# A change to a kernel

A Trainium2 kernel in raw Bass. Each change is traced through the code before it is run; then its result is given, and at the end why.

## The inputs

From the reference program:

~~~python
D_MODEL = 1024
BATCH = 1
SEQ = 1024
DEPTH = 2
A_HEADS = 8
A_HEAD_DIM = 64
A_WIDTH = A_HEADS * A_HEAD_DIM
IDX_HEADS = 8
IDX_DIM = 64
TOPK_MAX = 256
Q_BLOCK = 128
REL_BUCKETS = 32
REL_MAX_DIST = 128
B_HEADS = 4
B_KEY_DIM = 64
B_VAL_DIM = 128
B_KEY_WIDTH = B_HEADS * B_KEY_DIM
B_VAL_WIDTH = B_HEADS * B_VAL_DIM
GATE_RANK = 16
GATE_NORMALIZER = 16.0
GLA_CHUNK = 64
LRU_WIDTH = D_MODEL
LRU_BLOCKS = 4
LRU_BLOCK_DIM = LRU_WIDTH // LRU_BLOCKS
CONV_WIDTH = 4
LRU_C = 8.0
EPS = 1e-6
N_EVEN = (DEPTH + 1) // 2
N_ODD = DEPTH // 2
EVEN_SPLIT_SIZES = (
    A_WIDTH, A_WIDTH, A_WIDTH, A_WIDTH,
    IDX_HEADS * IDX_DIM, IDX_DIM, IDX_HEADS,
    B_KEY_WIDTH, B_KEY_WIDTH, B_VAL_WIDTH,
    B_VAL_WIDTH, GATE_RANK,
)
EVEN_IN = sum(EVEN_SPLIT_SIZES)
MIX_WIDTH_EVEN = A_WIDTH + B_VAL_WIDTH
kernel_name = "hybrid_dsa_gla_rglru_sandwich"
_drawn_inputs = setup_inputs
def setup_inputs(seed: int = 0) -> dict:
    key = jax.random.key(seed)
    ks = jax.random.split(key, 20)
    f32 = jnp.float32
    def nrm(k, shape, scale):
        return jax.random.normal(k, shape, f32) * scale
    u = jax.random.uniform(ks[16], (N_ODD, LRU_WIDTH), f32, 0.9, 0.999)
    a0 = u ** (1.0 / LRU_C)
    return {
        'x': nrm(ks[0], (BATCH, SEQ, D_MODEL), 1.0),
        'rel_bias': nrm(ks[1], (REL_BUCKETS, A_HEADS), 0.2),
        'pre_norm': 1.0 + nrm(ks[2], (DEPTH, D_MODEL), 0.05),
        'post_norm': 1.0 + nrm(ks[3], (DEPTH, D_MODEL), 0.05),
        'even_w_in': nrm(ks[4], (N_EVEN, D_MODEL, EVEN_IN), D_MODEL ** -0.5),
        'even_gate_w2': nrm(ks[5], (N_EVEN, GATE_RANK, B_KEY_WIDTH), GATE_RANK ** -0.5),
        'even_gate_b2': nrm(ks[6], (N_EVEN, B_KEY_WIDTH), 0.1),
        'even_w_out': nrm(ks[7], (N_EVEN, MIX_WIDTH_EVEN, D_MODEL), MIX_WIDTH_EVEN ** -0.5),
        'odd_w_in': nrm(ks[8], (N_ODD, D_MODEL, 2 * LRU_WIDTH), D_MODEL ** -0.5),
        'odd_conv_w': nrm(ks[9], (N_ODD, CONV_WIDTH, LRU_WIDTH), CONV_WIDTH ** -0.5),
        'odd_conv_b': nrm(ks[10], (N_ODD, LRU_WIDTH), 0.02),
        'odd_w_a': nrm(ks[11], (N_ODD, LRU_BLOCKS, LRU_BLOCK_DIM, LRU_BLOCK_DIM), LRU_BLOCK_DIM ** -0.5),
        'odd_b_a': nrm(ks[12], (N_ODD, LRU_WIDTH), 0.02),
        'odd_w_x': nrm(ks[13], (N_ODD, LRU_BLOCKS, LRU_BLOCK_DIM, LRU_BLOCK_DIM), LRU_BLOCK_DIM ** -0.5),
        'odd_b_x': nrm(ks[14], (N_ODD, LRU_WIDTH), 0.02),
        'odd_lambda': jnp.log(a0) - jnp.log1p(-a0),
        'odd_w_out': nrm(ks[15], (N_ODD, LRU_WIDTH, D_MODEL), LRU_WIDTH ** -0.5),
    }
def setup_inputs(seed=0):
    import zlib
    import numpy as np
    out = dict(_drawn_inputs(seed))
    spreads = {}
    factors = {'rel_bias': 3.087, 'odd_b_a': 22.387, 'odd_b_x': 8.0}
    for name, (base, spread) in spreads.items():
        noise = np.random.default_rng([zlib.crc32(name.encode()), seed]).standard_normal(out[name].shape)
        drawn = base * np.exp(spread * noise) if base else spread * noise
        out[name] = __import__('jax').numpy.asarray(drawn.astype(out[name].dtype))
    for name, factor in factors.items():
        out[name] = (out[name] * factor).astype(out[name].dtype)
    return out
~~~

## The kernel

This version passes the check below. Parts that the changes do not touch are left out, as marked.

~~~python
from contextlib import ExitStack, contextmanager
from itertools import zip_longest
import numpy as np
import concourse.bass as bass
from concourse import mybir
F32 = mybir.dt.float32
F32R = mybir.dt.float32r
BF16 = mybir.dt.bfloat16
I32 = mybir.dt.int32
ALU = mybir.AluOpType
ACT = mybir.ActivationFunctionType
P = 128
T = 1024
D = 1024
NT = T // P
KD = D // P
HALF = 512
A_HEADS, A_DIM = 8, 64
PAIRS = A_HEADS // 2
TOPK = 256
B_HEADS, B_KEY, B_VAL = 4, 64, 128
CHUNK = 64
NCH = T // CHUNK
RANK = 16
BUCKETS, MAX_DIST = 32, 128
NEAR = 2 * P
LRU_BLOCKS = 4
EPS = 1e-6
LRU_C = 8.0
NEG = -3.0e38
AQ, AK, AV, AG = 0, 512, 1024, 1536
# ... lines 32 to 37 left out
LOGIT_SCALE = (A_DIM ** -0.5, 1.0)
# ... lines 39 to 42 left out
        self.sem, self.n = sem, 0
    def __call__(self, ins, by=1):
# ... lines 45 to 48 left out
def rounds(eng, count, *per_round):
    bases = [t.n for t, _ in per_round]
    with eng.Fori(0, count) as i:
        for (t, step), base in zip(per_round, bases):
            t.n = base + i * step
        yield i
    for (t, step), base in zip(per_round, bases):
        t.n = base + count * step
def build(nc, x, rel_bias, pre_norm, post_norm, even_w_in, even_gate_w2, gate_b2, even_w_out,
          odd_w_in, odd_channels, odd_w_a, odd_w_x, odd_w_out, near_buckets, out):
    ctx = ExitStack()
    KB = 1024
    BASE = 16512
    R0, R1, R2, R3 = BASE, BASE + 64 * KB, BASE + 128 * KB, BASE + 168 * KB
    R4 = R3 + 39424
    def at(name, shape, dt, offset):
        return nc.alloc_sbuf_tensor_at(name, shape, dt, offset=offset)
    def dram(name, shape):
        return nc.dram_tensor(name, shape, F32).ap()
    def sem(name):
        return ctx.enter_context(nc.semaphore(name))
    hH = at("hH", [P, KD, T], F32R, R0)
    hL = at("hL", [P, KD, T], F32R, R0 + 32 * KB)
    woH = at("woH", [P, KD, D], F32R, R0)
    woL = at("woL", [P, KD, D], F32R, R0 + 32 * KB)
    y = at("y", [P, KD, T], F32, R0)
    xc = at("xc", [P, 2, T], F32, R0 + 32 * KB)
    xcH = at("xcH", [P, 2, T], F32R, R0 + 40 * KB)
    xcL = at("xcL", [P, 2, T], F32R, R0 + 48 * KB)
    raw = at("raw", [P, 2, KD, P], F32, R2)
    raw_row = at("raw_row", [P, 2, D], F32, R2)
    wH = at("wH", [P, 4, KD, P], F32R, R2 + 8 * KB)
    wL = at("wL", [P, 4, KD, P], F32R, R2 + 24 * KB)
# ... lines 82 to 146 left out
    mixT = at("mixT", [P, KD, T], F32, R1 + 16 * KB)
    g_back = at("g_back", [P, NT, B_HEADS * B_VAL], F32, R3)
    gt = at("gt", [P, 2, T], F32, R2 + 16 * KB)
    sg = at("sg", [P, 2, T], F32, R2 + 32 * KB)
    msH = at("msH", [P, 2, KD, P], F32R, R2 + 16 * KB)
    msL = at("msL", [P, 2, KD, P], F32R, R2 + 32 * KB)
    xt1 = at("xt1", [P, 2, D], F32, R3)
    tmp1 = at("tmp1", [P, 2, D], F32, R3 + 8 * KB)
    hn1 = at("hn1", [P, 2, D], F32, R3 + 16 * KB)
    junk2 = at("junk2", [P, D], BF16, R3 + 24 * KB)
    wpre1 = at("wpre1", [P, D], F32, R3 + 26 * KB)
# ... lines 158 to 179 stand in the diff
    ssq, rms, rstd = small[:, 2:10], small[:, 10:18], small[:, 18:26]
    mx, nmx, lsum, rl = small[:, 176:180], small[:, 180:184], small[:, 30:34], small[:, 172:176]
    b2 = small[:, 34:36]
# ... lines 183 to 185 left out
    conv_w = small[:, 68:100].rearrange("p (c j) -> p c j", j=4)
    conv_b, bias_a, bias_x = small[:, 100:108], small[:, 108:116], small[:, 116:124]
    lam, lam_e, lam_p, lam_n = (small[:, 124 + 8 * n:132 + 8 * n] for n in range(4))
    lam_z = small[:, 164:172]
    ps = ctx.enter_context(nc.psum_tensor("ps", [P, 8, HALF], F32))
# ... lines 191 to 196 left out
    def row(a):
        return bass.AP(tensor=a.tensor, offset=a.offset, ap=[[0, P], [1, D]])
    C_BQK, C_BV, C_AG, C_BG, C_AV, C_PAIR, C_WOE, C_ODD, C_WOO = 4, 8, 12, 16, 20, 24, 32, 40, 56
# ... lines 200 to 214 left out
    raw_in = [sem("raw_in0"), sem("raw_in1")]
    mixed_in, mixed_pad, mixed_hi, mixed_lo = sem("mixed_in"), sem("mixed_pad"), sem("mixed_hi"), sem("mixed_lo")
    w_hi, w_lo = sem("w_hi"), sem("w_lo")
# ... lines 218 to 228 left out
        sem(n) for n in ("kn_full", "kn_ready", "att_full", "att_ready", "u_full", "st_ready", "o_full", "o_out", "gla_norm", "gla_scaled"))
    gla_root, upper_used = sem("gla_root"), sem("upper_used")
    gla_out = [sem("gla_out0"), sem("gla_out1")]
    near_in = [sem(f"near_in{i}") for i in range(4)]
    near_ready = sem("near_ready")
    s_full, s_masked, max_ready, exp_done = ([sem(f"{n}{e}") for e in range(2)] for n in ("s_full", "s_masked", "max_ready", "exp_done"))
    turn_full, turn_out, pv_done, out_done = sem("turn_full"), sem("turn_out"), sem("pv_done"), sem("out_done")
    gt_in = [sem("gt_in0"), sem("gt_in1")]
    g_back_in, sig_done, silu_done, mixT_full, mix_done = (sem(n) for n in ("g_back_in", "sig_done", "silu_done", "mixT_full", "mix_done"))
    row_in, units_begun = sem("row_in"), sem("units_begun")
    ms_hi, ms_lo, mix_full, post_rms, post_done, x1_ready = (sem(n) for n in ("ms_hi", "ms_lo", "mix_full", "post_rms", "post_done", "x1_ready"))
    x1_in, x1_out = [sem("x1_in0"), sem("x1_in1")], [sem("x1_out0"), sem("x1_out1")]
    rms1_ready, h1_ready, h1_turned, h1h_done, h1l_done = (sem(n) for n in ("rms1_ready", "h1_ready", "h1_turned", "h1h_done", "h1l_done"))
    par_in, lam_1, lam_3 = sem("par_in"), sem("lam_1"), sem("lam_3")
# ... lines 243 to 253 stand in the diff
    def PAIR_BANK(p, f):
        return (0, 7)[f % 2] if p == 0 else 0
    def keys(qb):
# ... lines 257 to 287 left out
    def _(sp):
        def load_raw(c):
            if c >= 2:
                sp.wait_ge(w_lo, c - 1)
            starts = {0: IQ, C_BQK: BQ, C_BV: BV, C_AG: AG, C_BG: BG, C_AV: AV}
            if c < C_PAIR:
                at_col = starts[c // 4 * 4] + c % 4 * P
                src = w_even[:, :, at_col:at_col + P]
            elif c < C_WOE:
                at_col = (AQ, AK)[c % 2] + (c - C_PAIR) // 2 * P
                src = w_even[:, :, at_col:at_col + P]
            elif c < C_ODD or c >= C_WOO:
                k = c - (C_WOE if c < C_ODD else C_WOO)
                w = even_w_out if c < C_ODD else odd_w_out
# ... lines 302 to 309 stand in the diff
            if t >= 2:
                sp.wait_ge(h_ready, t - 1)
            sp.dma_start(xt0[:, t % 2, :], x[0, t * P:(t + 1) * P, :]).then_inc(x_in[t % 2], 16)
        sp.dma_start(wpre0[:, :], row(pre_norm[0])).then_inc(small_in, 16)
        load_x(0)
        load_x(1)
        load_raw(0)
        load_raw(1)
# ... lines 318 to 363 left out
        for k in range(2, KD):
            load_raw(C_WOE + k)
        load_raw(C_ODD)
        load_raw(C_ODD + 1)
        sp.wait_ge(out_done, NU)
        sp.dma_start(g_back[:, :, :], gla_d.rearrange("(t p) n -> p t n", p=P)).then_inc(g_back_in, 16)
        sp.dma_start(wpost[:, :], row(post_norm[0])).then_inc(row_in, 16)
        for k in range(KD):
# ... lines 372 to 377 stand in the diff
            if t < NT:
                if t >= 2:
                    sp.wait_ge(x1_out[t % 2], 16 * (t // 2))
                    sp.wait_ge(h1_ready, t - 1)
                sp.dma_start(xt1[:, t % 2, :], x[0, t * P:(t + 1) * P, :]).then_inc(x1_in[t % 2], 16)
            if t >= 1 and t - 1 < NT:
                u = t - 1
                sp.wait_ge(x1_ready, u + 1)
                sp.dma_start(x1_d[u * P:(u + 1) * P, :], xt1[:, u % 2, :]).then_inc(x1_out[u % 2], 16)
        for e in range(2):
            sp.wait_ge(x1_out[e], 16 * NT // 2)
        sp.wait_ge(h1_ready, NT)
        def load_gates(n):
# ... lines 391 to 407 stand in the diff
            sp.wait_ge(x2_ready, t + 1)
            sp.dma_start(out[0, t * P:(t + 1) * P, :], tmp2[:, t % 2, :]).then_inc(o2_out[t % 2], 16)
            if t + 2 < NT:
                sp.dma_start(xt2[:, t % 2, :], x1_d[(t + 2) * P:(t + 3) * P, :]).then_inc(x2_in[t % 2], 16)
        for e in range(2):
            sp.wait_ge(o2_out[e], 16 * NT // 2)
    @block.gpsimd
# ... lines 415 to 424 stand in the diff
        pool.memset(ident[:, :], 0.0).then_inc(pool_step, 1)
        pool.memset(epst, EPS).then_inc(const_done, 1)
# ... lines 427 to 432 left out
        for c in range(4):
            low(c)
        pool.wait_ge(mixed_hi, 1)
        pool.tensor_tensor(mxL[:, :, :], rawm[:, :, :], mxH[:, :, :].bitcast(F32), ALU.subtract).then_inc(mixed_lo, 1)
# ... lines 437 to 489 left out
        def near_bias(u):
# ... lines 491 to 497 left out
            dst = mask_of(qb)[:, (qb + 1) * P - w:]
# ... lines 499 to 501 left out
        for a in range(1, STEPS):
# ... lines 503 to 511 left out
            if 25 <= a < 33:
                low(C_WOE + a - 25)
        for k in range(KD):
            pool.wait_ge(sig_done, k + 1)
            pool.tensor_tensor(sg[:, k % 2, :], gt[:, k % 2, :], sg[:, k % 2, :], ALU.mult).then_inc(silu_done, 1)
        low(C_ODD)
        low(C_ODD + 1)
        for t in range(NT):
            pool.wait_ge(ms_hi, t + 1)
            if t >= 2:
# ... lines 522 to 551 stand in the diff
            act.wait_ge(raw_in[c % 2], 16 * (c // 2 + 1))
            if C_WOE <= c < C_ODD or c >= C_WOO:
# ... lines 554 to 562 stand in the diff
            act.activation(wH[:, dst_slot(c), :, :], raw[:, c % 2, :, :], ACT.Copy).then_inc(w_hi, 1)
        steps = Tally(act_step)
        def own(ins):
            steps(ins)
            act.wait_ge(act_step, steps.n)
        def square(t, tile, ss, junk):
            own(act.activation(junk[:, :], tile, ACT.Square, accum_out=ss[:, t:t + 1]))
        def root(t, ss, done):
            act.activation(rms[:, t:t + 1], ss[:, t:t + 1], ACT.Sqrt, bias=epst, scale=1.0 / D).then_inc(done, 1)
# ... lines 572 to 607 left out
        for hf in range(2):
# ... lines 609 to 678 left out
        for t in range(NT + 1):
# ... lines 680 to 684 left out
            if t:
# ... lines 686 to 692 left out
                act.activation(g_st[:, u % 2, :], ps[:, b, :], ACT.Copy)
                for h in range(B_HEADS):
                    ins = act.activation(gjunk[:, h, :], ps[:, b, h * B_VAL:(h + 1) * B_VAL], ACT.Square,
                                         accum_out=gssq[:, u * B_HEADS + h:u * B_HEADS + h + 1])
                ins.then_inc(o_out, 1)
                act.wait_ge(o_out, u + 1)
                four = slice(u * B_HEADS, (u + 1) * B_HEADS)
                act.activation(grms[:, four], gssq[:, four], ACT.Sqrt, bias=epst, scale=1.0 / B_VAL).then_inc(gla_root, 1)
# ... lines 701 to 707 stand in the diff
            if p >= 2:
                act.wait_ge(s_full[1], NT * (p - 1))
            act.activation(qkH[p % 2][:, j, hf * HALF:(hf + 1) * HALF], ps[:, PAIR_BANK(p, f), :], ACT.Copy,
                           scale=LOGIT_SCALE[j]).then_inc(proj_high, 1)
        def high_pair(c):
            act.wait_ge(raw_in[c % 2], 16 * (c // 2 + 1))
            act.wait_ge(proj_full, Q_PAIR + 4 * ((c - C_PAIR) // 2 - 1) + 3 + c % 2)
            act.activation(wH[:, c % 2, :, :], raw[:, c % 2, :, :], ACT.Copy).then_inc(w_hi, 1)
# ... lines 716 to 763 left out
        for t in range(NT + 1):
            if t < NT:
                b = S_BANK[t % 2]
                act.wait_ge(mix_full, t + 1)
                own(act.activation(junk2[:, :].rearrange("p (b w) -> p b w", b=2), ps[:, b:b + 2, :], ACT.Square, accum_out=ssq[:, t:t + 1]))
                root(t, ssq, post_rms)
                if t + 2 < NT:
                    split_mix(t + 2)
                act.wait_ge(x1_ready, t + 1)
                square(t, xt1[:, t % 2, :], ssq, junk2)
                root(t, ssq, rms1_ready)
            if t:
                u = t - 1
                act.wait_ge(h1_turned, u + 1)
# ... lines 778 to 891 stand in the diff
                dve.wait_ge(rms_ready, t + 1)
                own(dve.reciprocal(rstd[:, t:t + 1], rms[:, t:t + 1]))
                if t >= 2:
                    dve.wait_ge(h_turned, t - 1)
                dve.scalar_tensor_tensor(hn0[:, t % 2, :], xt0[:, t % 2, :], rstd[:, t:t + 1], wpre0[:, :],
                                         ALU.mult, ALU.mult).then_inc(h_ready, 1)
            if t:
                u = t - 1
                dve.wait_ge(hh_done, u + 1)
                b = S_BANK[u % 2]
                toks = slice(u * P, (u + 1) * P)
                dve.tensor_tensor(hL[:, :, toks], ps[:, b:b + 2, :].rearrange("p b (k n) -> p (b k) n", n=P),
                                  hH[:, :, toks].bitcast(F32), ALU.subtract).then_inc(hl_done, 1)
        for c in range(4):
            for hf in range(2):
                cols = slice(hf * HALF, (hf + 1) * HALF)
                dve.wait_ge(proj_high, 2 * c + hf + 1)
                dve.tensor_tensor(iqL[:, c, cols], ps[:, hf, :], iqH[:, c, cols].bitcast(F32), ALU.subtract).then_inc(proj_free, 1)
        for hf in range(2):
            cols = slice(hf * HALF, (hf + 1) * HALF)
# ... lines 912 to 935 left out
        def count(qb, threshold, op, dst, upper=False):
# ... lines 937 to 959 left out
        for first, end, upper in ((0, BITS - 1 - 16, True), (BITS - 1 - 16, BITS - 1, False)):
# ... lines 961 to 984 left out
        for hf in range(2):
# ... lines 986 to 1085 left out
        for hf in range(2):
# ... lines 1087 to 1103 left out
        for k in range(KD):
            dve.wait_ge(mixT_full, k + 1)
            dve.wait_ge(silu_done, k + 1)
            b = S_BANK[k % 2]
# ... lines 1108 to 1128 stand in the diff
                    dve.wait_ge(h1_turned, t - 1)
                dve.scalar_tensor_tensor(hn1[:, t % 2, :], xt1[:, t % 2, :], rstd[:, t:t + 1], wpre1[:, :],
                                         ALU.mult, ALU.mult).then_inc(h1_ready, 1)
            if t:
                u = t - 1
                dve.wait_ge(h1h_done, u + 1)
                toks = slice(u * P, (u + 1) * P)
                for i in range(2):
# ... lines 1137 to 1191 stand in the diff
        def own(ins):
            steps(ins)
            pe.wait_ge(pe_step, steps.n)
        def three(dst, lhs, rhs, k, nk):
            (lH, lL), (rH, rL) = lhs, rhs
            pe.matmul(dst, lH, rH, start=k == 0, stop=False)
            pe.matmul(dst, lH, rL, start=False, stop=False)
            return pe.matmul(dst, lL, rH, start=False, stop=k == nk - 1)
        def weights_first(bank, weights, hf, xs=(lambda k: hH[:, k, :], lambda k: hL[:, k, :]), ks=range(KD)):
            cols = slice(hf * HALF, (hf + 1) * HALF)
            for k in ks:
                last = three(ps[:, bank, :], [w[:, k, :] for w in weights], [h(k)[:, cols] for h in xs], k, KD)
            return last
        def column_chunk(c, s, q, parity):
            pe.wait_ge(w_lo, c + 1)
# ... lines 1207 to 1213 stand in the diff
        def turn_h(t, src, first_bank, full):
            for k in range(KD):
                last = pe.transpose(ps[:, first_bank + k // 4, k % 4 * P:(k % 4 + 1) * P], src[:, t % 2, k * P:(k + 1) * P], ident[:, :])
            last.then_inc(full, 1)
        for t in range(NT):
# ... lines 1219 to 1221 left out
            turn_h(t, hn0, S_BANK[t % 2], h_turned)
        for c in range(4):
            pe.wait_ge(w_lo, c + 1)
# ... lines 1225 to 1231 left out
        for hf in range(2):
# ... lines 1233 to 1235 left out
        for t in range(NT):
            last = pe.matmul(ps[:, 0, t * A_HEADS:(t + 1) * A_HEADS], iwblr[0:A_HEADS, t * P:(t + 1) * P],
# ... lines 1238 to 1417 left out
        def out_tile(t, s, mh, ml, woh, wol, lo_done, freed, full):
            pe.wait_ge(lo_done, t + 1)
            if freed is not None:
                pe.wait_ge(freed, t - 1)
            for hf in range(2):
                cols = slice(hf * HALF, (hf + 1) * HALF)
                for k in range(KD):
                    last = three(ps[:, S_BANK[s] + hf, :], (mh[:, s, k, :], ml[:, s, k, :]), (woh[:, k, cols], wol[:, k, cols]), k, KD)
            last.then_inc(full, 1)
        def turn_h1(t, s):
            pe.wait_ge(h1_ready, t + 1)
            if not (isinstance(t, int) and t == 0):
                pe.wait_ge(h1l_done, t)
            for k in range(KD):
                last = pe.transpose(ps[:, 6 + k // 4, k % 4 * P:(k % 4 + 1) * P], hn1[:, s, k * P:(k + 1) * P], ident[:, :])
            last.then_inc(h1_turned, 1)
        even = (msH, msL, woH, woL, ms_lo)
        out_tile(0, 0, *even, None, mix_full)
        out_tile(1, 1, *even, None, mix_full)
        turn_h1(0, 0)
        with rounds(pe, (NT - 2) // 2) as i:
# ... lines 1439 to 1465 stand in the diff
                            last = three(ps[:, S_BANK[g] + hf, :],
# ... lines 1467 to 1479 stand in the diff
def laid_out(inputs):
    arrays = {name: np.ascontiguousarray(inputs[name]) for name in _WHOLE}
# ... lines 1482 to 1515 left out
~~~

## The check

Each version is built for the chip and then run in the instruction-level simulator with its race detector on. The run must end, and the outputs must be finite and agree with the reference within bounds. A version can fail by a data race, a semaphore race, a deadlock, NaN or inf, wrong values, a read of memory that it has not written, or a refusal by the build. The simulator fills memory that was never written with NaN and refuses most reads of bytes that still belong to an earlier tile. The race detector takes semaphore waits and drains, with what follows from them, as order. Queue order serves between TensorE's matmuls and transposes, except in the row-tile case below; on another engine it does not order a compute instruction's write after an earlier compute instruction's read, whatever the distance. It also counts as data races, when nothing orders them, two engines on one PSUM bank and 32-partition quadrant, reads included; two matmuls from different row tiles of one tiling mode into one bank and quadrant; and two Pool instructions in which different Q7 cores both read or both write the same 16 partitions, the cores being counted from each operand's start partition. A wait on an engine's compute instruction covers its earlier compute instructions. Most reads of SBUF or PSUM bytes last written under another tensor's name are refused, padding included.

## Change 1, to the kernel above

~~~diff
--- before.py
+++ after.py
@@ -158,22 +158,27 @@
     wpost = at("wpost", [P, D], F32, R3 + 33280)
     h1H = at("h1H", [P, KD, T], F32R, R1 + 16 * KB)
     h1L = [at("h1L0", [P, KD // 2, T], F32R, R1), at("h1L1", [P, KD // 2, T], F32R, R1 + 48 * KB)]
-    gw_raw = at("gw_raw", [P, 2, 2, 2 * P], F32, R3)
-    gwH = at("gwH", [P, 2, 2, 2 * P], F32R, R3 + 4 * KB)
-    gwL = at("gwL", [P, 2, 2, 2 * P], F32R, R3 + 8 * KB)
-    t_r = at("t_r", [P, T], F32, R3 + 12 * KB)
-    t_i = at("t_i", [P, T], F32, R3 + 16 * KB)
-    t_a = at("t_a", [P, T], F32, R3 + 20 * KB)
-    t_t = at("t_t", [P, T], F32, R3 + 24 * KB)
+    w_slot_H = [at(f"w_slot_H{i}", [P, KD, P], F32R, R2 + off * KB) for i, off in enumerate((8, 12, 16))]
+    w_slot_L = [at(f"w_slot_L{i}", [P, KD, P], F32R, R2 + off * KB) for i, off in enumerate((24, 28, 20))]
+    xr = at("xr", [P, 2, T + 4], F32, R2 + 32 * KB)
+    gw_raw = at("gw_raw", [P, 2, 2, 2 * P], F32, R3 + 1 * KB)
+    gwH = at("gwH", [P, 2, 2, 2 * P], F32R, R3 + 5 * KB)
+    gwL = at("gwL", [P, 2, 2, 2 * P], F32R, R3 + 9 * KB)
+    t_r = at("t_r", [P, 2, T], F32, R3 + 13 * KB)
+    t_i = at("t_i", [P, 2, T], F32, R3 + 21 * KB)
+    t_a = at("t_a", [P, 2, T], F32, R3 + 29 * KB)
     silu_g = at("silu_g", [P, 2, T], F32, R0 + 56 * KB)
-    xr = at("xr", [P, T + 4], F32, R3 + 28 * KB)
-    w2oH = at("w2oH", [P, KD, D], F32R, R1)
-    w2oL = at("w2oL", [P, KD, D], F32R, R1 + 32 * KB)
-    ysH = at("ysH", [P, 2, KD, P], F32R, R2 + 16 * KB)
-    ysL = at("ysL", [P, 2, KD, P], F32R, R2 + 32 * KB)
-    xt2 = at("xt2", [P, 2, D], F32, R3)
-    tmp2 = at("tmp2", [P, 2, D], F32, R3 + 8 * KB)
-    junk3 = at("junk3", [P, D], BF16, R3 + 16 * KB)
+    ys_at = [R2 + 32 * KB, R2 + 36 * KB] + [R0 + (40 + 4 * i) * KB for i in range(4)] + [R0 + 32 * KB, R0 + 36 * KB]
+    ysH = [at(f"ysH{k}", [P, T], F32R, ys_at[k]) for k in range(KD)]
+    ysL = [at(f"ysL{k}", [P, T], F32R, R0 + 4 * k * KB) for k in range(KD)]
+    w2_at = [(R3 + 5 * KB, R3 + 9 * KB), (R2 + 12 * KB, R2 + 28 * KB), (R2 + 16 * KB, R2 + 20 * KB)]
+    w2_at += [(R1 + 8 * i * KB, R1 + (8 * i + 4) * KB) for i in range(KD - 3)]
+    w2oH = [at(f"w2oH{k}", [P, D], F32R, w2_at[k][0]) for k in range(KD)]
+    w2oL = [at(f"w2oL{k}", [P, D], F32R, w2_at[k][1]) for k in range(KD)]
+    wpost2 = at("wpost2", [P, D], F32, R3 + 1 * KB)
+    xt2 = at("xt2", [P, 2, D], F32, R0 + 56 * KB)
+    tmp2 = at("tmp2", [P, 2, D], F32, R3 + 21 * KB)
+    junk3 = at("junk3", [P, D], BF16, R3 + 29 * KB)
     ident = at("ident", [P, P], F32, R4)
     small = at("small", [P, 200], F32, R4 + 512)
     epst, onet = small[:, 0:1], small[:, 1:2]
@@ -243,11 +248,22 @@
     gw_in, gw_hi, gw_lo, gw_used = sem("gw_in"), sem("gw_hi"), sem("gw_lo"), sem("gw_used")
     xr_ready, conv_done, xch_done, xcl_done = sem("xr_ready"), sem("conv_done"), sem("xch_done"), sem("xcl_done")
     odd_full, xr_pad, sgg_done, silu_g_done = sem("odd_full"), sem("xr_pad"), sem("sgg_done"), sem("silu_g_done")
+    input_gated = sem("input_gated")
     gate_full, gate_sig, decay_done, tanh_done, ratio_done, mult_done, y_done = (
         sem(n) for n in ("gate_full", "gate_sig", "decay_done", "tanh_done", "ratio_done", "mult_done", "y_done"))
     x2_in, o2_out = [sem("x2_in0"), sem("x2_in1")], [sem("o2_out0"), sem("o2_out1")]
     ys_hi, ys_lo, mix2_full, post2_rms, post2_done, x2_ready = (sem(n) for n in ("ys_hi", "ys_lo", "mix2_full", "post2_rms", "post2_done", "x2_ready"))
     dve_step, act_step, pool_step, pe_step = sem("dve_step"), sem("act_step"), sem("pool_step"), sem("pe_step")
+    ODD_SEQ = [(0, 0), (0, 1), (1, 0), (1, 1), (0, 2), (0, 3), (2, 0), (2, 1),
+               (1, 2), (1, 3), (3, 0), (3, 1), (2, 2), (2, 3), (3, 2), (3, 3)]
+    ODD_HALVES = [(0, 0), (1, 0), (0, 1), (1, 1)] + [(i, hf) for i in range(2, len(ODD_SEQ)) for hf in range(2)]
+    ODD_BANK = [0, 1, 6, 7]
+    W2_BANK = [2, 4, 0, 6]
+    def odd_half(n, m, hf):
+        return ODD_HALVES.index((ODD_SEQ.index((n, m)), hf))
+    def evictions(i):
+        conv = sum(ODD_SEQ[c][1] < 2 for c, hf in ODD_HALVES[:i + 1])
+        return conv, i + 1 - conv
     S_BANK = [2, 4]
     IX_BANK = [2, 4, 6]
     TURN_BANK = [1, 6]
@@ -302,8 +318,8 @@
                 sp.dma_start(raw_row[:, c % 2, :], w[0, k * P:(k + 1) * P, :]).then_inc(raw_in[c % 2], 16)
                 return
             else:
-                n, j = divmod(c - C_ODD, 4)
-                at_col = j // 2 * D + (2 * n + j % 2) * P
+                n, m = ODD_SEQ[c - C_ODD]
+                at_col = m // 2 * D + (2 * n + m % 2) * P
                 src = w_odd[:, :, at_col:at_col + P]
             sp.dma_start(raw[:, c % 2, :, :], src).then_inc(raw_in[c % 2], 16)
         def load_x(t):
@@ -372,6 +388,8 @@
             if k >= 2:
                 sp.wait_ge(silu_done, k - 1)
             sp.dma_start(gt[:, k % 2, :], gate_d[k]).then_inc(gt_in[k % 2], 16)
+        load_raw(C_ODD + 2)
+        load_raw(C_ODD + 3)
         sp.wait_ge(mix_done, KD)
         sp.dma_start(wpre1[:, :], row(pre_norm[1])).then_inc(row_in, 16)
         for t in range(NT + 2):
@@ -391,17 +409,18 @@
             for g, w in enumerate((odd_w_a, odd_w_x)):
                 sp.dma_start(gw_raw[:, g, :, :], w[0, n].rearrange("(k p) e -> p k e", p=P)).then_inc(gw_in, 16)
         load_gates(0)
-        for n in range(LRU_BLOCKS):
-            for j in range(4):
-                c = C_ODD + 4 * n + j + 2
-                load_raw(c)
-            if n + 1 < LRU_BLOCKS:
-                sp.wait_ge(gw_lo, n + 1)
-                load_gates(n + 1)
+        for i in range(4, len(ODD_SEQ)):
+            if i in (5, 9, 13):
+                sp.wait_ge(gw_lo, i // 4)
+                load_gates(i // 4)
+            load_raw(C_ODD + i)
+        load_raw(C_WOO)
+        load_raw(C_WOO + 1)
+        sp.wait_ge(gw_lo, LRU_BLOCKS)
+        sp.dma_start(wpost2[:, :], row(post_norm[1])).then_inc(row_in, 16)
         for k in range(2, KD):
             load_raw(C_WOO + k)
-        sp.wait_ge(y_done, KD + 2)
-        sp.dma_start(wpost[:, :], row(post_norm[1])).then_inc(row_in, 16)
+        sp.wait_ge(y_done, KD)
         for t in range(2):
             sp.dma_start(xt2[:, t % 2, :], x1_d[t * P:(t + 1) * P, :]).then_inc(x2_in[t % 2], 16)
         for t in range(NT):
@@ -415,10 +434,15 @@
     def _(pool):
         def low(c):
             pool.wait_ge(w_hi, c + 1)
-            if C_WOE <= c < C_ODD or c >= C_WOO:
-                k = c - (C_WOE if c < C_ODD else C_WOO)
-                hi, lo = (woH, woL) if c < C_ODD else (w2oH, w2oL)
-                pool.tensor_tensor(lo[:, k, :], raw_row[:, c % 2, :], hi[:, k, :].bitcast(F32), ALU.subtract).then_inc(w_lo, 1)
+            if C_WOE <= c < C_ODD:
+                k = c - C_WOE
+                pool.tensor_tensor(woL[:, k, :], raw_row[:, c % 2, :], woH[:, k, :].bitcast(F32), ALU.subtract).then_inc(w_lo, 1)
+            elif c >= C_WOO:
+                k = c - C_WOO
+                pool.tensor_tensor(w2oL[k][:, :], raw_row[:, c % 2, :], w2oH[k][:, :].bitcast(F32), ALU.subtract).then_inc(w_lo, 1)
+            elif c >= C_ODD:
+                s = (c - C_ODD) % 3
+                pool.tensor_tensor(w_slot_L[s][:, :, :], raw[:, c % 2, :, :], w_slot_H[s][:, :, :].bitcast(F32), ALU.subtract).then_inc(w_lo, 1)
             else:
                 s = dst_slot(c)
                 pool.tensor_tensor(wL[:, s, :, :], raw[:, c % 2, :, :], wH[:, s, :, :].bitcast(F32), ALU.subtract).then_inc(w_lo, 1)
@@ -522,30 +546,17 @@
                 pool.wait_ge(mix_full, t - 1)
             pool.tensor_tensor(msL[:, t % 2, :, :], mixT[:, :, t * P:(t + 1) * P], msH[:, t % 2, :, :].bitcast(F32),
                                ALU.subtract).then_inc(ms_lo, 1)
-        def low_odd(c, s):
-            pool.wait_ge(w_hi, c + 1)
-            pool.tensor_tensor(wL[:, s, :, :], raw[:, s % 2, :, :], wH[:, s, :, :].bitcast(F32), ALU.subtract).then_inc(w_lo, 1)
         def low_gates(n):
             pool.wait_ge(gw_hi, n + 1)
             pool.tensor_tensor(gwL[:, :, :, :], gw_raw[:, :, :, :], gwH[:, :, :, :].bitcast(F32), ALU.subtract).then_inc(gw_lo, 1)
-        def odd_weights(n, last):
-            low_odd(C_ODD + 4 * n + 2, 2)
-            low_odd(C_ODD + 4 * n + 3, 3)
-            low_gates(n)
-            if not last:
-                low_odd(C_ODD + 4 * n + 4, 0)
-                low_odd(C_ODD + 4 * n + 5, 1)
-        with rounds(pool, LRU_BLOCKS - 1) as n:
-            odd_weights(n, False)
-        odd_weights(LRU_BLOCKS - 1, True)
+        for i in range(2, len(ODD_SEQ)):
+            if i == 3:
+                low_gates(0)
+            if i in (7, 11, 15):
+                low_gates(i // 4)
+            low(C_ODD + i)
         for k in range(KD):
             low(C_WOO + k)
-        for t in range(NT):
-            pool.wait_ge(ys_hi, t + 1)
-            if t >= 2:
-                pool.wait_ge(mix2_full, t - 1)
-            pool.tensor_tensor(ysL[:, t % 2, :, :], y[:, :, t * P:(t + 1) * P], ysH[:, t % 2, :, :].bitcast(F32),
-                               ALU.subtract).then_inc(ys_lo, 1)
     @block.scalar
     def _(act):
         def high(c):
@@ -554,9 +565,20 @@
                 k = c - (C_WOE if c < C_ODD else C_WOO)
                 if c < C_ODD:
                     act.wait_ge(proj_full, Q_PAIR + 4 * PAIRS)
+                    act.activation(woH[:, k, :], raw_row[:, c % 2, :], ACT.Copy).then_inc(w_hi, 1)
                 else:
-                    act.wait_ge(odd_full, 5 + 8 * LRU_BLOCKS)
-                act.activation((woH if c < C_ODD else w2oH)[:, k, :], raw_row[:, c % 2, :], ACT.Copy).then_inc(w_hi, 1)
+                    act.wait_ge(gate_full, 4 * LRU_BLOCKS)
+                    if k >= 2:
+                        act.wait_ge(odd_full, len(ODD_HALVES) - (2 if k == 2 else 0))
+                    act.activation(w2oH[k][:, :], raw_row[:, c % 2, :], ACT.Copy).then_inc(w_hi, 1)
+                return
+            if c >= C_ODD:
+                i = c - C_ODD
+                if i == 2:
+                    act.wait_ge(mix_full, NT)
+                if i >= 3:
+                    act.wait_ge(odd_full, ODD_HALVES.index((i - 3, 1)) + 1)
+                act.activation(w_slot_H[i % 3][:, :, :], raw[:, c % 2, :, :], ACT.Copy).then_inc(w_hi, 1)
                 return
             if 4 <= c < C_PAIR + 2:
                 act.wait_ge(proj_full, used_up(c - (4 if c < C_AV + 2 else 2)))
@@ -701,7 +723,6 @@
         act.wait_ge(par_in, 16)
         own(act.activation(lam_e, lam, ACT.Abs))
         act.activation(lam_e, lam_e, ACT.Exp, scale=-1.0).then_inc(lam_1, 1)
-        act.sem_inc(gate_sig, 1)
         def split_pair(p, f):
             hf, j = divmod(f, 2)
             act.wait_ge(proj_full, Q_PAIR + 4 * p + f + 1)
@@ -778,114 +799,113 @@
                 act.activation(h1H[:, :, u * P:(u + 1) * P], ps[:, 6:8, :].rearrange("p b (k n) -> p (b k) n", n=P),
                                ACT.Copy).then_inc(h1h_done, 1)
         act.wait_ge(xr_pad, 1)
-        def high_odd(c, s, n):
-            act.wait_ge(odd_full, 3 + 2 * (c - C_ODD - 2))
-            act.activation(wH[:, s, :, :], raw[:, s % 2, :, :], ACT.Copy).then_inc(w_hi, 1)
-        def gates_of(n, j):
-            J = 2 * n + j
-            act.wait_ge(y_done, J + 2)
-            for g, dst, bias in ((0, t_r, bias_a), (1, t_i, bias_x)):
-                act.wait_ge(gate_full, 1 + 4 * n + 2 * j + g + 1)
-                b = S_BANK[g]
-                act.activation(dst[:, :].rearrange("p (b w) -> p b w", b=2), ps[:, b:b + 2, :], ACT.Sigmoid,
-                               bias=bias[:, bass.ds(J, 1)]).then_inc(gate_sig, 1)
-            act.wait_ge(gate_sig, 1 + 4 * n + 2 * j + 1)
-            act.activation(t_a[:, :], t_r[:, :], ACT.Exp, scale=lam_n[:, bass.ds(J, 1)]).then_inc(decay_done, 1)
-            act.activation(t_t[:, :], t_r[:, :], ACT.Tanh, scale=lam_p[:, bass.ds(J, 1)]).then_inc(tanh_done, 1)
-        def root_of(n, j):
-            act.wait_ge(ratio_done, 2 * n + j + 1)
-            act.activation(t_r[:, :], t_t[:, :], ACT.Sqrt).then_inc(mult_done, 1)
-        def xr_of(n, j):
-            for hf in range(2):
-                act.wait_ge(odd_full, 5 + 8 * n + 2 * j + hf + 1)
-                act.wait_ge(conv_done, 1 + 2 * n + j)
-                act.activation(xr[:, 3 + hf * HALF:3 + (hf + 1) * HALF], ps[:, hf, :], ACT.Copy).then_inc(xr_ready, 1)
+        def xr_of(n, j, hf):
+            i = odd_half(n, j, hf)
+            act.wait_ge(odd_full, i + 1)
+            if n and hf == 0:
+                act.wait_ge(conv_done, 2 * (n - 1) + j + 1)
+            act.activation(xr[:, j, 3 + hf * HALF:3 + (hf + 1) * HALF], ps[:, ODD_BANK[i % 4], :], ACT.Copy).then_inc(xr_ready, 1)
         def xch_of(n, j):
-            act.wait_ge(gate_full, 1 + 4 * n)
-            act.wait_ge(conv_done, 1 + 2 * n + j + 1)
+            if n:
+                act.wait_ge(gate_full, 4 * n)
+            act.wait_ge(conv_done, 2 * n + j + 1)
             act.activation(xcH[:, j, :], xc[:, j, :], ACT.Copy).then_inc(xch_done, 1)
-        def second_weights(n):
-            for m in (2, 3):
-                act.wait_ge(raw_in[m % 2], 16 * (2 * n + C_ODD // 2 + 2))
-                high_odd(C_ODD + 4 * n + m, m, n)
         def gate_weights(n):
             act.wait_ge(gw_in, 32 * n + 32)
-            act.wait_ge(gate_full, 1 + 4 * n)
+            if n:
+                act.wait_ge(gate_full, 4 * n)
             act.activation(gwH[:, :, :, :], gw_raw[:, :, :, :], ACT.Copy).then_inc(gw_hi, 1)
-        def next_weights(n, j):
-            act.wait_ge(raw_in[j], 16 * (2 * n + C_ODD // 2 + 3))
-            high_odd(C_ODD + 4 * n + 4 + j, j, n)
         def silu_of(n, j):
-            act.wait_ge(y_done, 2 * n + j + 1)
+            if n:
+                act.wait_ge(y_done, 2 * (n - 1) + j + 1)
             for hf in range(2):
-                act.wait_ge(odd_full, 5 + 8 * n + 4 + 2 * j + hf + 1)
-                act.activation(silu_g[:, j, hf * HALF:(hf + 1) * HALF], ps[:, hf, :], ACT.Sigmoid).then_inc(sgg_done, 1)
-        def ahead(n, next_weights):
-            second_weights(n + 1)
-            gates_of(n, 0)
-            xr_of(n + 1, 0)
-            root_of(n, 0)
-            gates_of(n, 1)
-            xch_of(n + 1, 0)
-            xr_of(n + 1, 1)
-            root_of(n, 1)
-            gate_weights(n + 1)
-            xch_of(n + 1, 1)
+                i = odd_half(n, 2 + j, hf)
+                act.wait_ge(odd_full, i + 1)
+                act.activation(silu_g[:, j, hf * HALF:(hf + 1) * HALF], ps[:, ODD_BANK[i % 4], :], ACT.Sigmoid).then_inc(sgg_done, 1)
+        def sigmoids(n):
+            if n:
+                act.wait_ge(y_done, 2 * n)
             for j in range(2):
-                if next_weights:
-                    next_weights(n + 1, j)
-                silu_of(n + 1, j)
+                for g, dst, bias in ((0, t_r, bias_a), (1, t_i, bias_x)):
+                    act.wait_ge(gate_full, 4 * n + 2 * j + g + 1)
+                    b = S_BANK[g]
+                    act.activation(dst[:, j, :].rearrange("p (b w) -> p b w", b=2), ps[:, b:b + 2, :], ACT.Sigmoid,
+                                   bias=bias[:, 2 * n + j:2 * n + j + 1]).then_inc(gate_sig, 1)
+        def decays(n):
+            act.wait_ge(gate_sig, 4 * n + 4)
+            for j in range(2):
+                J = 2 * n + j
+                act.activation(t_a[:, j, :], t_r[:, j, :], ACT.Exp, scale=lam_n[:, J:J + 1])
+                act.activation(y[:, J, :], t_r[:, j, :], ACT.Tanh, scale=lam_p[:, J:J + 1]).then_inc(tanh_done, 1)
+        def roots(n):
+            for j in range(2):
+                act.wait_ge(ratio_done, 2 * n + j + 1)
+                act.activation(t_r[:, j, :], y[:, 2 * n + j, :], ACT.Sqrt).then_inc(mult_done, 1)
+        def split_y(k):
+            if k < 2:
+                act.wait_ge(conv_done, 2 * LRU_BLOCKS)
+            elif k >= 6:
+                act.wait_ge(input_gated, 2 * LRU_BLOCKS)
+            act.wait_ge(y_done, k + 1)
+            act.activation(ysH[k][:, :], y[:, k, :], ACT.Copy).then_inc(ys_hi, 1)
         act.wait_ge(lam_3, 1)
-        second_weights(0)
-        xr_of(0, 0)
+        high(C_ODD + 2)
+        for j in range(2):
+            xr_of(0, j, 0)
         gate_weights(0)
-        xch_of(0, 0)
-        xr_of(0, 1)
-        xch_of(0, 1)
-        next_weights(0, 0)
-        silu_of(0, 0)
-        next_weights(0, 1)
-        silu_of(0, 1)
-        for_weights = LRU_BLOCKS - 2
-        with rounds(act, for_weights) as n:
-            ahead(n, next_weights)
-        ahead(for_weights, None)
+        for j in range(2):
+            xr_of(0, j, 1)
+            high(C_ODD + 3 + j)
+        for j in range(2):
+            xch_of(0, j)
+        for n in range(LRU_BLOCKS):
+            if n + 1 < LRU_BLOCKS:
+                for j in range(2):
+                    for hf in range(2):
+                        xr_of(n + 1, j, hf)
+                    high(C_ODD + ODD_SEQ.index((n + 1, j)) + 3)
+            sigmoids(n)
+            if n + 1 < LRU_BLOCKS:
+                gate_weights(n + 1)
+            decays(n)
+            if n + 1 < LRU_BLOCKS:
+                silu_of(n, 0)
+                high(C_ODD + ODD_SEQ.index((n, 2)) + 3)
+                for j in range(2):
+                    xch_of(n + 1, j)
+                roots(n)
+                silu_of(n, 1)
+                if n + 2 < LRU_BLOCKS:
+                    high(C_ODD + ODD_SEQ.index((n, 3)) + 3)
         n = LRU_BLOCKS - 1
         for k in range(2):
             high(C_WOO + k)
-        gates_of(n, 0)
+            split_y(k)
+        split_y(2)
+        silu_of(n, 0)
+        split_y(3)
+        roots(n)
         high(C_WOO + 2)
-        root_of(n, 0)
+        split_y(4)
+        split_y(5)
+        silu_of(n, 1)
         high(C_WOO + 3)
-        gates_of(n, 1)
+        split_y(6)
         high(C_WOO + 4)
-        high(C_WOO + 5)
-        root_of(n, 1)
-        high(C_WOO + 6)
-        high(C_WOO + 7)
-        act.wait_ge(y_done, KD + 2)
-        def split_y(t):
-            if t >= 2:
-                act.wait_ge(mix2_full, t - 1)
-            act.activation(ysH[:, t % 2, :, :], y[:, :, t * P:(t + 1) * P], ACT.Copy).then_inc(ys_hi, 1)
-        split_y(0)
-        split_y(1)
+        split_y(7)
+        for k in range(5, KD):
+            high(C_WOO + k)
         for t in range(NT):
-            b = S_BANK[t % 2]
+            b = W2_BANK[t % 4]
             act.wait_ge(mix2_full, t + 1)
             own(act.activation(junk3[:, :].rearrange("p (b w) -> p b w", b=2), ps[:, b:b + 2, :], ACT.Square, accum_out=ssq[:, t:t + 1]))
             root(t, ssq, post2_rms)
-            if t + 2 < NT:
-                split_y(t + 2)
     @block.vector
     def _(dve):
         steps = Tally(dve_step)
         def own(ins):
             steps(ins)
             dve.wait_ge(dve_step, steps.n)
-        dve.sem_inc(conv_done, 1)
-        dve.sem_inc(silu_g_done, 2)
-        dve.sem_inc(y_done, 2)
         dve.wait_ge(small_in, 16)
         for t in range(NT + 1):
             if t < NT:
@@ -1108,21 +1128,20 @@
             dve.tensor_tensor(mixT[:, k, :].rearrange("p (b w) -> p b w", b=2), ps[:, b:b + 2, :],
                               sg[:, k % 2, :].rearrange("p (b w) -> p b w", b=2), ALU.mult).then_inc(mix_done, 1)
         dve.wait_ge(row_in, 32)
-        def after(t, full_rms, xt, tmp, x_in_sems, posts, xs, wait_out=None):
-            b = S_BANK[t % 2]
+        def after(t, b, weight, full_rms, xt, tmp, x_in_sems, posts, xs, wait_out=None):
             dve.wait_ge(full_rms, t + 1)
             own(dve.reciprocal(rstd[:, t:t + 1], rms[:, t:t + 1]))
             if wait_out is not None:
                 wait_out()
             dve.scalar_tensor_tensor(tmp[:, t % 2, :].rearrange("p (b w) -> p b w", b=2), ps[:, b:b + 2, :], rstd[:, t:t + 1],
-                                     wpost[:, :].rearrange("p (b w) -> p b w", b=2), ALU.mult, ALU.mult).then_inc(posts, 1)
+                                     weight[:, :].rearrange("p (b w) -> p b w", b=2), ALU.mult, ALU.mult).then_inc(posts, 1)
             dve.wait_ge(posts, t + 1)
             dve.wait_ge(x_in_sems[t % 2], 16 * (t // 2 + 1))
             dst = xt if wait_out is None else tmp
             dve.tensor_tensor(dst[:, t % 2, :], xt[:, t % 2, :], tmp[:, t % 2, :], ALU.add).then_inc(xs, 1)
         for t in range(NT + 1):
             if t < NT:
-                after(t, post_rms, xt1, tmp1, x1_in, post_done, x1_ready)
+                after(t, S_BANK[t % 2], wpost, post_rms, xt1, tmp1, x1_in, post_done, x1_ready)
                 dve.wait_ge(rms1_ready, t + 1)
                 own(dve.reciprocal(rstd[:, t:t + 1], rms[:, t:t + 1]))
                 if t >= 2:
@@ -1137,55 +1156,94 @@
                     ins = dve.tensor_tensor(h1L[i][:, :, toks], ps[:, 6 + i, :].rearrange("p (k n) -> p k n", n=P),
                                             h1H[:, 4 * i:4 * i + 4, toks].bitcast(F32), ALU.subtract)
                 ins.then_inc(h1l_done, 1)
-        dve.memset(xr[:, 0:3], 0.0).then_inc(xr_pad, 1)
         dve.wait_ge(mix_full, NT)
+        dve.memset(xr[:, :, 0:3], 0.0).then_inc(xr_pad, 1)
         def convolve(n, j):
-            J = bass.ds(2 * n + j, 1)
-            dve.wait_ge(xr_ready, 4 * n + 2 * j + 2)
-            own(dve.tensor_scalar(xc[:, j, :], xr[:, 0:T], conv_w[:, J, 0], conv_b[:, J], ALU.mult, ALU.add))
+            J = 2 * n + j
+            if n:
+                dve.wait_ge(input_gated, 2 * (n - 1) + j + 1)
+            dve.wait_ge(xr_pad, 1)
+            dve.wait_ge(xr_ready, evictions(odd_half(n, j, 1))[0])
+            own(dve.tensor_scalar(xc[:, j, :], xr[:, j, 0:T], conv_w[:, J:J + 1, 0], conv_b[:, J:J + 1], ALU.mult, ALU.add))
             for i in range(1, 4):
-                ins = dve.scalar_tensor_tensor(xc[:, j, :], xr[:, i:i + T], conv_w[:, J, i], xc[:, j, :], ALU.mult, ALU.add)
+                ins = dve.scalar_tensor_tensor(xc[:, j, :], xr[:, j, i:i + T], conv_w[:, J:J + 1, i], xc[:, j, :], ALU.mult, ALU.add)
                 if i < 3:
                     own(ins)
                 else:
                     ins.then_inc(conv_done, 1)
-        def split_and_silu(n):
-            for j in range(2):
-                dve.wait_ge(xch_done, 2 * n + j + 1)
-                dve.tensor_tensor(xcL[:, j, :], xc[:, j, :], xcH[:, j, :].bitcast(F32), ALU.subtract).then_inc(xcl_done, 1)
-            for j in range(2):
-                for hf in range(2):
-                    cols = slice(hf * HALF, (hf + 1) * HALF)
-                    dve.wait_ge(sgg_done, 4 * n + 2 * j + hf + 1)
-                    dve.tensor_tensor(silu_g[:, j, cols], ps[:, hf, :], silu_g[:, j, cols], ALU.mult).then_inc(silu_g_done, 1)
+        def low_conv(n, j):
+            dve.wait_ge(xch_done, 2 * n + j + 1)
+            dve.tensor_tensor(xcL[:, j, :], xc[:, j, :], xcH[:, j, :].bitcast(F32), ALU.subtract).then_inc(xcl_done, 1)
+        def gate_input(n, j):
+            dve.wait_ge(gate_sig, 4 * n + 2 * j + 2)
+            dve.tensor_tensor(t_i[:, j, :], t_i[:, j, :], xc[:, j, :], ALU.mult).then_inc(input_gated, 1)
+        def ratio(n, j):
+            dve.wait_ge(tanh_done, 2 * n + j + 1)
+            own(dve.tensor_tensor(t_r[:, j, :], t_a[:, j, :], t_a[:, j, :], ALU.mult))
+            dve.scalar_tensor_tensor(y[:, 2 * n + j, :], t_r[:, j, :], 1.0, y[:, 2 * n + j, :], ALU.add, ALU.mult).then_inc(ratio_done, 1)
+        def silu_half(n, j, hf):
+            i = odd_half(n, 2 + j, hf)
+            cols = slice(hf * HALF, (hf + 1) * HALF)
+            dve.wait_ge(sgg_done, evictions(i)[1])
+            dve.tensor_tensor(silu_g[:, j, cols], ps[:, ODD_BANK[i % 4], :], silu_g[:, j, cols], ALU.mult).then_inc(silu_g_done, 1)
         def recur(n, j):
-            dve.wait_ge(tanh_done, 2 * n + j + 1)
-            own(dve.tensor_tensor(t_r[:, :], t_a[:, :], t_a[:, :], ALU.mult))
-            dve.scalar_tensor_tensor(t_t[:, :], t_r[:, :], 1.0, t_t[:, :], ALU.add, ALU.mult).then_inc(ratio_done, 1)
-            dve.wait_ge(gate_sig, 1 + 4 * n + 2 * j + 2)
-            own(dve.tensor_tensor(t_i[:, :], t_i[:, :], xc[:, j, :], ALU.mult))
             dve.wait_ge(mult_done, 2 * n + j + 1)
-            own(dve.tensor_tensor(t_i[:, :], t_i[:, :], t_r[:, :], ALU.mult))
-            dve.wait_ge(decay_done, 2 * n + j + 1)
-            yt = y[:, bass.ds(2 * n + j, 1), :].rearrange("p a n -> p (a n)")
-            own(dve.tensor_tensor_scan(yt, t_a[:, :], t_i[:, :], 0.0, ALU.mult, ALU.add))
-            dve.tensor_tensor(yt, yt, silu_g[:, j, :], ALU.mult).then_inc(y_done, 1)
+            dve.wait_ge(input_gated, 2 * n + j + 1)
+            own(dve.tensor_tensor(t_i[:, j, :], t_i[:, j, :], t_r[:, j, :], ALU.mult))
+            own(dve.tensor_tensor_scan(y[:, 2 * n + j, :], t_a[:, j, :], t_i[:, j, :], 0.0, ALU.mult, ALU.add))
+        def gated(n, j):
+            dve.wait_ge(silu_g_done, 4 * n + 2 * j + 2)
+            dve.tensor_tensor(y[:, 2 * n + j, :], y[:, 2 * n + j, :], silu_g[:, j, :], ALU.mult).then_inc(y_done, 1)
+        def low_y(k):
+            dve.wait_ge(ys_hi, k + 1)
+            dve.tensor_tensor(ysL[k][:, :], y[:, k, :], ysH[k][:, :].bitcast(F32), ALU.subtract).then_inc(ys_lo, 1)
         for j in range(2):
             convolve(0, j)
-        split_and_silu(0)
-        with rounds(dve, LRU_BLOCKS - 1, (steps, 2 * 3 + 2 * 4)) as n:
+        for j in range(2):
+            low_conv(0, j)
+        for n in range(LRU_BLOCKS - 1):
+            for j in range(2):
+                gate_input(n, j)
+                convolve(n + 1, j)
+            for j in range(2):
+                ratio(n, j)
+            for hf in range(2):
+                silu_half(n, 0, hf)
+            dve.wait_ge(gate_full, 4 * n + 4)
+            for j in range(2):
+                low_conv(n + 1, j)
             for j in range(2):
                 recur(n, j)
-                convolve(n + 1, j)
-            split_and_silu(n + 1)
+            gated(n, 0)
+            for hf in range(2):
+                silu_half(n, 1, hf)
+            gated(n, 1)
+        n = LRU_BLOCKS - 1
         for j in range(2):
-            recur(LRU_BLOCKS - 1, j)
+            gate_input(n, j)
+        for j in range(2):
+            ratio(n, j)
+        for k in range(3):
+            low_y(k)
+        for hf in range(2):
+            silu_half(n, 0, hf)
+        low_y(3)
+        recur(n, 0)
+        gated(n, 0)
+        recur(n, 1)
+        for k in (4, 5):
+            low_y(k)
+        for hf in range(2):
+            silu_half(n, 1, hf)
+        gated(n, 1)
+        for k in (6, 7):
+            low_y(k)
         dve.wait_ge(row_in, 48)
         for t in range(NT):
             def stored():
                 if t >= 2:
                     dve.wait_ge(o2_out[t % 2], 16 * (t // 2))
-            after(t, post2_rms, xt2, tmp2, x2_in, post2_done, x2_ready, stored)
+            after(t, W2_BANK[t % 4], wpost2, post2_rms, xt2, tmp2, x2_in, post2_done, x2_ready, stored)
     @block.tensor
     def _(pe):
         steps = Tally(pe_step)
@@ -1207,7 +1265,6 @@
             for hf in range(2):
                 pe.wait_ge(proj_free, q + hf - 1)
                 weights_first((parity + hf) % 2, (wH[:, s], wL[:, s]), hf).then_inc(proj_full, 1)
-        pe.sem_inc(gate_full, 1)
         pe.wait_ge(w2_in, 48)
         pe.matmul(ps[0:A_HEADS, 7, 0:3 * P], reltab[:, :], nbt[:, :], start=True, stop=True).then_inc(bias_sum, 1)
         pe.wait_ge(const_done, 3)
@@ -1439,27 +1496,25 @@
             for s in range(2):
                 out_tile(2 * i + s + 2, s, *even, post_done, mix_full)
                 turn_h1(2 * i + s + 1, 1 - s)
-        turn_h1(NT - 1, 1)
-        pe.sem_inc(odd_full, 5)
-        pe.wait_ge(post_done, NT)
-        pe.wait_ge(h1l_done, NT)
-        with rounds(pe, LRU_BLOCKS) as n:
-            for m in range(4):
-                pe.wait_ge(w_lo, C_ODD + 4 * n + m + 1)
-                for hf in range(2):
-                    if m in (1, 2):
-                        pe.wait_ge(xr_ready, 4 * n + 2 * m - 2 + hf + 1)
-                    else:
-                        pe.wait_ge(silu_g_done, 4 * n + (1 if m == 0 else 3) + hf)
-                    weights_first(hf, (wH[:, m], wL[:, m]), hf, xs=(lambda k: h1H[:, k, :], lambda k: h1L[k // 4][:, k % 4, :])).then_inc(odd_full, 1)
+        def odd_chunk(i):
+            c, hf = ODD_HALVES[i]
+            if hf == 0:
+                pe.wait_ge(w_lo, C_ODD + c + 1)
+            if i >= 4:
+                conv, gates = evictions(i - 4)
+                if ODD_SEQ[ODD_HALVES[i - 4][0]][1] < 2:
+                    pe.wait_ge(xr_ready, conv)
+                else:
+                    pe.wait_ge(silu_g_done, gates)
+            weights_first(ODD_BANK[i % 4], (w_slot_H[c % 3], w_slot_L[c % 3]), hf,
+                          xs=(lambda k: h1H[:, k, :], lambda k: h1L[k // 4][:, k % 4, :])).then_inc(odd_full, 1)
+        def block_gates(n):
             pe.wait_ge(xcl_done, 2 * n + 2)
             pe.wait_ge(gw_lo, n + 1)
             for j in range(2):
                 for g in range(2):
-                    if j == 1:
-                        pe.wait_ge(gate_sig, 1 + 4 * n + g + 1)
-                    else:
-                        pe.wait_ge(gate_sig, 1 + 4 * n)
+                    if 4 * n + 2 * j >= 2:
+                        pe.wait_ge(gate_sig, 4 * n + 2 * j + g - 1)
                     for hf in range(2):
                         cols = slice(hf * HALF, (hf + 1) * HALF)
                         for k in range(2):
@@ -1467,13 +1522,40 @@
                                          (gwH[:, g, k, j * P:(j + 1) * P], gwL[:, g, k, j * P:(j + 1) * P]),
                                          (xcH[:, k, cols], xcL[:, k, cols]), k, 2)
                     last.then_inc(gate_full, 1)
-        pe.wait_ge(w_lo, C_WOO + KD)
-        odd = (ysH, ysL, w2oH, w2oL, ys_lo)
-        out_tile(0, 0, *odd, None, mix2_full)
-        out_tile(1, 1, *odd, None, mix2_full)
-        with rounds(pe, (NT - 2) // 2) as i:
-            for s in range(2):
-                out_tile(2 * i + s + 2, s, *odd, post2_done, mix2_full)
+        odd_chunk(0)
+        odd_chunk(1)
+        turn_h1(NT - 1, 1)
+        pe.wait_ge(post_done, NT)
+        pe.wait_ge(h1h_done, NT)
+        pe.wait_ge(h1l_done, NT)
+        for i in range(2, 8):
+            odd_chunk(i)
+        for n in range(LRU_BLOCKS):
+            block_gates(n)
+            first = odd_half(n, 2, 0)
+            for i in range(first, min(first + 8, len(ODD_HALVES))):
+                odd_chunk(i)
+        def final_part(t, k):
+            toks = slice(t * P, (t + 1) * P)
+            for hf in range(2):
+                cols = slice(hf * HALF, (hf + 1) * HALF)
+                last = three(ps[:, W2_BANK[t % 4] + hf, :], (ysH[k][:, toks], ysL[k][:, toks]), (w2oH[k][:, cols], w2oL[k][:, cols]), k, KD)
+            return last
+        pe.wait_ge(gate_sig, 4 * LRU_BLOCKS)
+        for k in range(KD):
+            pe.wait_ge(w_lo, C_WOO + k + 1)
+            pe.wait_ge(ys_lo, k + 1)
+            for t in range(4):
+                if k == 0 and t >= 2:
+                    pe.wait_ge(silu_g_done, 4 * LRU_BLOCKS - 2 * (3 - t))
+                last = final_part(t, k)
+                if k == KD - 1:
+                    last.then_inc(mix2_full, 1)
+        for t in range(4, NT):
+            pe.wait_ge(post2_done, t - 3)
+            for k in range(KD):
+                last = final_part(t, k)
+            last.then_inc(mix2_full, 1)
     ctx.close()
 _WHOLE = ["x", "rel_bias", "pre_norm", "post_norm", "even_w_in", "even_gate_w2", "even_w_out", "odd_w_in",
           "odd_w_a", "odd_w_x", "odd_w_out"]
~~~

### Trace

1. Hunks in order.
- Allocation: adds `w_slot_H/L` (3 slots in R2), a two-plane `xr` at R2+32 KB, gate buffers from R3+1 KB, two-plane `t_r/t_i/t_a`, per-k `ysH/ysL/w2oH/w2oL`, and `wpost2`, `xt2`, `tmp2`, `junk3`.
- Tables: `ODD_SEQ` (16 chunks), `ODD_HALVES` (32), banks 0, 1, 6, 7, `W2_BANK`, `evictions`, sem `input_gated`.
- SP: odd loads follow `ODD_SEQ`, two of them earlier, gates at i = 5, 9, 13, `wpost2` after `gw_lo` 4.
- Pool: `low` gets a slot branch and loses the `ysL` work.
- ACT: `high` gets a slot branch; odd stage unrolled; primed increments removed.
- DVE: `after` takes bank and weight; odd stage split into smaller functions.
- PE: `odd_chunk`, `block_gates`, k-outer final product; `sem_inc` primings removed.

2. Space. `xr` is 2·1028·4 = 8224 bytes, so it runs from R2+32 KB to R3+32. Plane 1's data ends at byte 4112+1027·4 = 8220, inside the first bytes of `xt1`. Could ACT write there while the x1 store still reads? `xr_of(0, 1, 1)` follows `gate_weights(0)`, which waits `gw_in` 32. SP issues that load only after its waits on `x1_out` and `h1_ready`. Ordered. `gw_raw` starts at R3+1 KB, clear of it. `t_a` ends at R3+37 KB, below R4 (38.5 KB).

3. Weight slots. Slot 2 (R2+16 and R2+20 KB) lies on `msH`. ACT has `act.wait_ge(mix_full, NT)` for i = 2, and Pool follows through `w_hi`. Slots 0 and 1 occupy the bytes the old `wH`/`wL` slots 0 and 1 had. Reuse at i = 3 waits `odd_full` 3, where `ODD_HALVES.index((0, 1))` = 2, so chunk 0's second half is done. A middle case, i = 7, waits index((4,1))+1 = 10. Both are right.

4. Orders between ACT and Pool. ACT's `high` calls run +2, gates 0, +3, +4, +5, +6, gates 1, +7, +8, +9, +10, gates 2, +11, +12, +13, +14, gates 3, +15. Pool runs `low_gates` before 3, 7, 11 and 15. SP waits `gw_lo` 1, 2, 3 before loads 5, 9, 13. The sequences agree, with no cycle.

5. Semaphores without priming. `gate_sig` in `block_gates`: n=0, j=1 waits 1 and 2; n=1, j=0 waits 3 and 4; n=3, j=1 waits 13 and 14. Each covers the prior read of that bank pair. `xr_ready` for block 0 rises in the order (0,0), (1,0), (0,1), (1,1), as `ODD_HALVES` has it. `convolve(0,0)` waits `evictions(2)[0]` = 3. Consistent.

6. DVE reuse of `xc`. `convolve(1, 0)` overwrites `xc[:, 0]` after `input_gated` 1, a completion that also covers the earlier `low_conv` read. ACT's read was covered by `xch_done`. For `xcL`, `dve.wait_ge(gate_full, 4 * n + 4)` precedes the rewrite. `ratio` waits `tanh_done`, which covers the Exp before it on ACT. `roots` waits `ratio_done`, and `recur` waits `mult_done`.

7. PE chunk loop by hand. Chunks 0 and 1 read tokens 0-511, and `turn_h1(6, 0)` already waited `h1l_done` 6. Chunks 2..7 follow. Then `first = odd_half(n, 2, 0)` and `range(first, min(first + 8, 32))`:
- n=0: (0,2) sits at 4, first = 8, chunks 8..15.
- n=1: (1,2) sits at 8, first = 16, chunks 16..23.
- n=2: (2,2) sits at 12, first = 24, chunks 24..31.
- n=3: (3,2) sits at 14, first = 28, chunks 28..31.

So is something issued twice? Counting `ODD_SEQ`: (3,0), (3,1) at 10, 11; (2,2), (2,3) at 12, 13; (3,2), (3,3) at 14, 15. Yes: halves 28..31 run at the end of n=2 and again after `block_gates(3)`.

8. What holds the second pass back? For i = 28 the waits are `w_lo` C_ODD+15 and `silu_g_done` at `evictions(24)[1]` = 9, both already met for the first pass. Bank is `ODD_BANK[0]` = 0. The first pass of 28 raised `odd_full` to 29. ACT's `silu_of(3, 0)` waits exactly `odd_full` 29, then reads bank 0; DVE's `silu_half(3, 0, 0)` reads it after `sgg_done` 13. The second pass never waits on `silu_g_done` 13 or on those reads. `block_gates(3)` last waits `gate_sig` 14, while ACT reads bank 0 only after `gate_sig` 16, so that gives no order either. In the other direction, ACT is satisfied by the first increment, and its waits on `gate_full` 16 come from matmuls before the second pass. The write and the two reads of bank 0, all quadrants, are unordered. The Trainium skill's PSUM page says two engines on one bank and quadrant at once is a collision, reads included.

9. Same repeat, other banks and the weights. Halves 29, 30, 31 rewrite banks 1, 6, 7 beside their readers. `high(C_WOO + 2)` waits `odd_full` 30, met by the first pass, and writes `w2oH2` over slot 2 (R2+16 KB). The second run of halves 28 and 29 reads that slot with nothing between. `high(C_WOO + 3)` at 32 writes R1 over `h1L0`, again beside second-pass reads. These are further unordered pairs.

10. Does the repeat hang or change values? All its waits are already satisfied, so nothing stops. The data rewritten is equal unless weights are overwritten first, so values would probably survive on a normal schedule.

11. Final stage. `ysL[k]` lies exactly on `y[:, k]` and is written in place element for element. `ysH0`/`ysH1` over `xr` follow `conv_done` 8; `ysH6`/`ysH7` over `xc` follow `input_gated` 8. For t=2 (bank 0), PE waits `silu_g_done` 14; for t=3 (bank 6), 16. `post2_done` t-3 frees `W2_BANK[t % 4]`. `xt2` over `silu_g` follows `y_done` 8. These close.

12. Weighing. The only fault found is the duplicated run of halves 28..31 at n = 3. It is present on every schedule, because no semaphore relates the second writes of banks 0, 1, 6 and 7 to ACT's and DVE's reads. No build rule or deadlock comes before it. The forecast is that the race detector reports a data race, most likely on PSUM bank 0 between the repeated matmuls and the last block's sigmoid or silu read.

Verdict before the run: it fails with a data race (chance of passing: 4 in 100).

### Result

The version failed with a data race.

~~~text
PsumBankConflict: PSUM bank conflict (core 0): Activation READ(ps) and the earlier PE WRITE(ps) both use PSUM bank 0, partitions 0-31, and nothing orders them: the earlier instruction is PE instruction #4821 and engine Activation is only synchronized with PE instructions through #4797.
Prior Instruction I-9491 :  PE Matmult out=[dt.float32@ps_set:[[4096, 128], [1, 512]]] in=[dt.float32r@h1H_131_set+7168:[[8192, 128], [1, 512]], dt.float32r@w_slot_L2_139_set+896:[[1024, 128], [1, 128]]] start_tensor_calc=False stop_tensor_calc=True tile_size=(128, 128) tile_position=(0, 0)  update:S[odd_full]++1
Current Instruction I-2369 : ACT Activation wait:S[odd_full]>=29 out=[dt.float32@silu_g_147_set:[[2048, 128], [1, 512]]] in=[dt.float32@ps_set:[[4096, 128], [1, 512]], 0, 1, 0] func=ActivationFunctionType.Sigmoid  update:S[sgg_done]++1
~~~

## Trying a fix

Steps 7 and 8 found it: PE #4821 ends the second run of half 28 (`w_slot_L2`, bank 0), 24 matmuls after #4797, the end of `block_gates(3)`. Activation's `odd_full` 29 counts the first run. `first` must advance by eight, leaving n = 3 nothing.

~~~diff
--- before.py
+++ after.py
@@ -1533,5 +1533,5 @@
         for n in range(LRU_BLOCKS):
             block_gates(n)
-            first = odd_half(n, 2, 0)
+            first = 8 * n + 8
             for i in range(first, min(first + 8, len(ODD_HALVES))):
                 odd_chunk(i)
~~~

Halves 8 to 31 are now issued once, and range(32, 32) is empty at n = 3, so `odd_full` ends at 32 and the slot, h1 and bank reuses are held by real last reads. Halves 28 to 31 still precede `block_gates(3)`; they need `silu_g_done` 9 to 12, which block 2 supplies without gates of block 3, so no cycle appears. The remaining risk is a fault hidden in the final product or its reused bytes, where none was found. Chance of passing: 88 in 100.

The patched version passed the check.

The run confirms the cause and the slices 8..15, 16..23, 24..31 and none; the patched version was not run on a chip. The patch cures the fault: it deletes the repeated matmuls, adds no wait and gives up no overlap, since halves 28..31 stay ahead of `block_gates(3)`. The cause's "`first` must advance by eight" says too much: each half has to fall in one slice, and starts eight apart are one way to get that.

## Why change 1 failed

The deciding rule is the check's: two engines on one PSUM bank and 32-partition quadrant, reads included, need an order. The Trainium skill's PSUM page gives the same rule for the chip. Before the change, `with rounds(pe, LRU_BLOCKS) as n` with `for m in range(4)` issued each half once, so a count of `odd_full` named its only write.

A chip could be harmed: overlapping accesses raise `PSUM_COLLISION` and mostly return wrong data to readers. The repeat may also read `w_slot_H[2]` after `w2oH[2]` overwrites it.

The trace in hindsight. The forecast before the first run was right, by the true cause. Steps 7 and 8 decided it: halves 28..31 listed twice, then the missing wait for `silu_g_done` 13 and ACT's early satisfaction at `odd_full` 29; both recount correctly.

Step 10 is false in "The data rewritten is equal unless weights are overwritten first": with `start=k == 0` the repeat first replaces the bank with a partial product and rebuilds the sum over 24 matmuls, so a reader in between gets partial sums.

The failing run settles the bank 0 pair. Step 9's pairs on banks 1, 6, 7, on slot 2 and on `h1L0` were not reported; the patched version has none of them, as the repeat is gone.

To carry over. When a work list is consumed in per-block slices whose starts come from a lookup, write out every slice for every block and check that, with the items issued before the loop, they cover the list once each; a `min` with the list's length prevents overrun, not overlap. A repeated slice increments the same semaphore again, so that count does not order readers released by the first pass with the second; another wait would have to.
